# A change to a kernel

A Trainium2 kernel in raw Bass. Each change is traced through the code before it is run; then its result is given, and at the end why.

## The inputs

From the reference program:

~~~python
D_MODEL = 2048
BATCH = 1
SEQ = 256
DEPTH = 1
HEAD_DIM = 64
MIX_WIDTH = D_MODEL
SWA_WIDTH = 3 * MIX_WIDTH // 8
SWA_HEADS = SWA_WIDTH // HEAD_DIM
SWA_KV_HEADS = SWA_HEADS // 3
SWA_GROUP = SWA_HEADS // SWA_KV_HEADS
WINDOW = 128
SWA_BLOCK = 128
REL_BUCKETS = 32
REL_MAX_DIST = 128
GLA_WIDTH = 3 * MIX_WIDTH // 8
GLA_HEADS = 4
GLA_DV = GLA_WIDTH // GLA_HEADS
GLA_DK = GLA_DV // 2
GLA_LOWRANK = 16
GLA_CHUNK = 64
GATE_NORMALIZER = 16.0
GATE_LOG_MIN = -1.0
SB_WIDTH = MIX_WIDTH - SWA_WIDTH - GLA_WIDTH
SB_HEADS = SB_WIDTH // HEAD_DIM
SB_BLOCK = 128
D_FF = 4 * D_MODEL
RMS_EPS = 1e-6
NEG_INF = -1e30
PROJ_SIZES = (
    SWA_WIDTH, SWA_KV_HEADS * HEAD_DIM, SWA_KV_HEADS * HEAD_DIM,
    GLA_HEADS * GLA_DK, GLA_HEADS * GLA_DK, GLA_WIDTH, GLA_WIDTH, GLA_LOWRANK,
    SB_WIDTH, SB_WIDTH, SB_WIDTH,
)
PROJ_WIDTH = sum(PROJ_SIZES)
CTX_LEN = 256
GRID_W = 64
N_MIXERS = 3
MIXER_NA = 0
MIXER_GMLP = 1
MIXER_CONV = 2
NA_HEADS = 16
WIN_H = 8
WIN_W = 16
def setup_inputs(seed=0):
    out = dict(first_inputs(seed))
    for name, value in second_inputs(seed + 1).items():
        if name != "x":
            out[name + "_2"] = value
    return out
def setup_inputs(seed=0):
    import zlib
    import numpy as np
    out = dict(_drawn_inputs(seed))
    spreads = {}
    factors = {'swa_sinks': 4.052,
     'gla_gate_b': 4.154,
     'gla_norm': 3.685,
     'sb_out_norm': 2.789,
     'norm_mix_g_2': 8.0,
     'b_ada_2': 3.089,
     'na_q_g_2': 8.0,
     'na_k_g_2': 8.0,
     'na_rpb_2': 8.0,
     'ffn_conv_b_2': 27.274,
     'norm_ffn_g_2': 5.202}
    for name, (base, spread) in spreads.items():
        noise = np.random.default_rng([zlib.crc32(name.encode()), seed]).standard_normal(out[name].shape)
        drawn = base * np.exp(spread * noise) if base else spread * noise
        out[name] = __import__('jax').numpy.asarray(drawn.astype(out[name].dtype))
    for name, factor in factors.items():
        out[name] = (out[name] * factor).astype(out[name].dtype)
    return out
~~~

## The kernel

This version passes the check below. Parts that the changes do not touch are left out, as marked.

~~~python
import math
from contextlib import ExitStack, contextmanager
import numpy as np
import concourse.bass as bass
from concourse import mybir
F32 = mybir.dt.float32
F32R = mybir.dt.float32r
ACT = mybir.ActivationFunctionType
ALU = mybir.AluOpType
AXX = mybir.AxisListType.X
P = 128
S = 256
RT = S // P
D = 2048
KC = D // P
HD = 64
SWA_W = 768
DK, DV, LR, CH = 96, 192, 16, 64
SB_W = 512
NH, NHD = 16, 128
GRID, WIN_W = 64, 16
FFN = 5504
FC = FFN // P
EPS = 1e-6
NEG = -1e30
ADA_W = 768
TAIL_W = 384
ADA_N = 8
CTX_G = 3
PANELS_IN = [
    ("Q0", 0, 384), ("Q1", 384, 384), ("KV", 768, 512), ("CQ", 3600, 512), ("CK", 4112, 512), ("CV", 4624, 512),
    ("GQ", 1280, 384), ("BV0", 2048, 400), ("GK", 1664, 384), ("BV1", 2432, 384), ("BR0", 2816, 384),
    ("BR1", 3200, 384),
]
ORDER_OUT, EARLY = [0, 1, 2, 6, 7, 3, 4, 5], 6
RING = 4
U_IN = 0
BIAS_U = 24
U_OUT = U_IN + 8 * len(PANELS_IN)
U_MLP = U_OUT + 8 * 4
U_NA = U_MLP + 8 * 32
U_WO = U_NA + 12 * 8
U_FFN = U_WO + 8 * 4
U_LAST = U_FFN + 2 * 96
U_DOWN = U_LAST + 4 * 8 + 2 * 8
CONST = {}
_at = 0
for _name, _w in (("ident", 128), ("ones", 128), ("namask", 64), ("tri", 128), ("strict", 128), ("negstrict", 128),
                  ("swamask", 256), ("glamask", 128), ("reset", 256), ("bucket", 256)):
    CONST[_name] = (_at, _at + _w)
    _at += _w
NCONST = _at
def shape_constants():
    c = np.zeros((P, NCONST), np.float32)
    p, f = np.arange(P)[:, None], np.arange(P)[None, :]
    def put(name, v):
        a, b = CONST[name]
        c[:v.shape[0], a:b] = v
    put("ident", (p == f).astype(np.float32))
    put("ones", np.ones((P, P), np.float32))
    put("tri", (p >= f).astype(np.float32))
    put("strict", (p < f).astype(np.float32))
    put("negstrict", np.where(p < f, 0.0, NEG).astype(np.float32))
    put("swamask", np.concatenate([np.where(f > p, 0.0, NEG), np.where(f <= p, 0.0, NEG)], 1).astype(np.float32))
    qc, kc = np.arange(P)[:, None] % GRID, np.arange(GRID)[None, :]
    first = np.clip(qc - WIN_W // 2, 0, GRID - WIN_W)
    put("namask", np.where((kc >= first) & (kc < first + WIN_W), 0.0, NEG).astype(np.float32))
    put("glamask", ((p // CH == f // CH) & (p <= f)).astype(np.float32))
    put("reset", np.broadcast_to((np.arange(S) % CH != 0).astype(np.float32), (P, S)))
    dist = (-np.arange(S)) % P
    ratio = np.log(np.maximum(dist, 1).astype(np.float32) / np.float32(16)) / np.float32(math.log(128 / 16))
    large = np.minimum(16 + (ratio * np.float32(16)).astype(np.int32), 31)
    bucket = np.where(dist < 16, dist, large)
    put("bucket", (np.arange(32)[:, None] == bucket[None, :]).astype(np.float32))
    return c
COLS0 = [("norm_mix", 0, 16), ("norm_mlp", 16, 16), ("norm_mix_g_2", 32, 16), ("norm_ffn_g_2", 48, 16),
         ("c_2", 64, 16), ("c_ctx_2", 80, 16)]
R_MIXG, R_QG, R_KG = 96, 112, 113
C_ADAB, C_GATEB, C_CONV = 114, 210, 214
NCOLS = C_CONV + 4 * 2 * FC
NROWS_DMA = 2 + 8 + 8
AHEAD = 2
NA_SCALE = float(NHD) ** -0.5
# ... lines 84 to 90 stand in the diff
    def mark(self, ins):
        ins.then_inc(self.sem, 1)
        self.n += 1
    def wait(self, back=0):
        value = self.n - back
        for var, per in self.turns:
            value = var * per + value
        self.eng.wait_ge(self.sem, value)
    def done(self, ins):
        self.mark(ins)
        self.wait()
    @contextmanager
    def loop(self, start, end, per):
        enter = self.n
        self.n = enter - start * per
        at = self.n
        with self.eng.Fori(start, end) as var:
            self.turns.append((var, per))
            yield var
            self.turns.pop()
        assert self.n - at == per, f"{self.n - at} steps in a turn"
        self.n = enter + (end - start) * per
def program(nc, t, out):
    ctx = ExitStack()
    with ctx:
        def sb(name, shape, dt=F32):
            return ctx.enter_context(nc.sbuf_tensor(name, shape, dt))
        def sem(name):
            return ctx.enter_context(nc.semaphore(name))
        raw = sb("raw", [P, RING, 1024])
        whi = sb("whi", [P, RING, 1024], F32R)
        wlo = sb("wlo", [P, RING, 1024], F32R)
        act2 = sb("act2", [P, 2, KC, 2 * S], F32R)
        ahi, alo = act2[:, 0], act2[:, 1]
        both = act2.rearrange("p h k t -> p h (k t)")
        def own_rows(h, c, t0, n):
            return act2[:, h, c, S + t0:S + t0 + n]
        def ctx_rows(h, c, t0, n):
            at = (512 * c + 512) % (512 * KC)
            return both[:, h, at + t0:at + t0 + n]
        x = sb("x", [P, RT, D])
        cols = sb("cols", [P, NCOLS])
        mods = sb("mods", [P, 96])
        modc = sb("modc", [P, 48])
        cond = sb("cond", [P, 32])
        stat = sb("stat", [P, 168])
        psq, rms2 = sb("psq", [P, RT, 4]), sb("rms2", [P, RT])
        fsq, fsum, frms = sb("fsq", [P, 4, 4]), sb("fsum", [P, 4]), sb("frms", [P, 3, RT])
        acc3 = sb("acc3", [P, TAIL_W])
        tabp = acc3[:, 0:P]
        dec = sb("dec", [P, 16])
        nst = sb("nst", [P, 48])
        coefs = sb("coefs", [P, 48])
        ones_r = sb("ones_r", [P, P], F32R)
        with nc.sbuf_tensor("cst", [P, NCONST], F32) as cst, nc.sbuf_tensor("arena", [P, 17152], F32) as arena:
            pass
        first_dead = CONST["tri"][0]
        sb("kept_consts", [P, first_dead])
        nsq_hi = sb("nsq_hi", [P, 1024], F32R)
        sb("other_areas", [P, NCONST - first_dead - 1024 + 9472])
        nsq_lo = sb("nsq_lo", [P, 1024], F32R)
        sb("last_areas", [P, 17152 - 9472 - 1024])
        ps = ctx.enter_context(nc.psum_tensor("ps", [P, 8, 512], F32))
        G = [ps[:, 0:2, :], ps[:, 2:4, :]]
        Gf = [g.rearrange("p a b -> p (a b)") for g in G]
        X = [ps[:, 4 + b, :] for b in range(4)]
        Z = [ps[:, 4 * q:4 * q + 4, :] for q in range(2)]
        ADA_AT = [ps[:, 3, :], ps[:, 7, :]]
        GD = [ps[:, 4 * q:4 * q + 2, :] for q in range(2)]
        X01 = ps[:, 4:6, :].rearrange("p a b -> p (a b)")
        def C(name):
            return cst[:, CONST[name][0]:CONST[name][1]]
        def area(first, *shape):
            n = int(np.prod(shape))
            v = arena[:, first:first + n]
            if len(shape) == 1:
                return v
            names = "abcd"[:len(shape)]
            return v.rearrange(f"p ({' '.join(names)}) -> p {' '.join(names)}",
                               **{names[i]: shape[i] for i in range(len(shape) - 1)})
# ... lines 171 to 258 left out
        ada_done, ada_mm, ada_col = sem("ada_done"), sem("ada_mm"), sem("ada_col")
# ... lines 260 to 406 left out
        def _(pool):
# ... lines 408 to 470 left out
            with pool.Fori(1, ADA_N - 1) as s:
# ... lines 472 to 494 left out
            for e, steps in ((4, (0, 1)), (5, (2, 3)), (6, (4, 5)), (7, (6, 7))):
                ada_load(ADA_N - 1, e)
# ... lines 497 to 972 left out
        def _(dve):
# ... lines 974 to 1291 left out
            def mlp_half(g, up, cx, last=False):
                s = g * 2 + (0 if up else 1)
                for i in range(2):
                    u0 = g * 64 + (16 * i + (U_MLP if up else U_MLP + 32))
                    for j in range(4, 20):
# ... lines 1297 to 1301 left out
                        slot = 16 * i + j - 4
                        ada_slot(s, [k for k in range(16) if 27 * k // 15 == slot], cx)
# ... lines 1304 to 1321 left out
            def ada_out_wide(s, cx, s_at):
# ... lines 1323 to 1325 left out
                dve.tensor_copy(mods[:, bass.ds(s * 6, 6)], ADA_AT[s_at][:, 0:6]).then_inc(ada_col, 1)
# ... lines 1327 to 1350 left out
            dve.wait_ge(ada_col, 2 * CTX_G)
# ... lines 1352 to 1355 left out
                                         op0=ALU.add, op1=ALU.mult).then_inc(coef_ok, 1)
            dve.wait_ge(ctx_rs, 1)
            dve.tensor_reduce(ssum[:, 10:12], fsq[:, 0:2, 0:2], AXX, ALU.add).then_inc(ctx_rs, 1)
            dve.wait_ge(ctx_rs, 3)
            dve.tensor_scalar(ctxr[:, 1, :], ctxr[:, 1, :], rstd[:, 11:12], None, ALU.mult).then_inc(ctx_ok, 1)
            mlp_half(3, True, False)
            dve.wait_ge(nf_in, 16)
            mlp_half(3, False, False, True)
            cs3 = slice(1536, D)
            for r in range(RT):
                ins = dve.tensor_tensor(xs[:, r, cs3], x[:, r, cs3], nfin[:, cs3], ALU.mult)
                if r == 0:
                    ins.then_inc(y_ok, 1)
                else:
                    own.done(ins)
            own.done(dve.tensor_tensor_reduce(ps[:, 3, :], xs[:, 1, cs3], xs[:, 1, cs3], 1.0, 0.0, ALU.mult, ALU.add, fsq[:, 3, 3:4]))
            dve.wait_ge(fsq_ok, 1)
            own.done(dve.tensor_reduce(fsum[:, :], fsq[:, :, :], AXX, ALU.add))
            own.done(dve.tensor_scalar(frms[:, 0, :], fsum[:, 0:2], EPS / D, EPS * EPS, ALU.mult, ALU.add))
            dve.scalar_tensor_tensor(out=frms[:, 0, :], in0=fsum[:, 2:4], scalar=1.0 / D, in1=frms[:, 0, :],
                                     op0=ALU.mult, op1=ALU.add).then_inc(fvar_ok, 1)
            def scale_piece(c, dst, src, by):
                cs = slice(512 * c, 512 * c + 512)
                dve.tensor_scalar(dst[:, 1, cs], src[:, 1, cs], by, None, ALU.mult).then_inc(xs_v, 1)
            dve.wait_ge(coef_ok, 2)
            dve.wait_ge(frms_ok, 1)
            scale_piece(0, xs, xs, frms[:, 1, 1:2])
            scale_piece(1, xs, xs, frms[:, 1, 1:2])
            split(U_NA, 3)
            turn_step(4, 0)
            scale_piece(2, xs, xs, frms[:, 1, 1:2])
            turn_step(4, 1)
            scale_piece(3, xs, xs, frms[:, 1, 1:2])
            for at in range(2, 8):
                turn_step(4, at)
            def residual_row(r):
                if r == 0:
                    dve.wait_ge(r1_ok, 1)
                own.done(dve.scalar_tensor_tensor(out=x[:, r, :], in0=x[:, r, :], scalar=frms[:, 2, r:r + 1], in1=nfin,
                                                  op0=ALU.mult, op1=ALU.mult))
                if r == 1:
                    dve.sem_inc(x2_ok, 1)
            def spread_early(m):
                if m in (1, 2):
                    residual_row(m - 1)
                if m == 3:
                    dve.wait_ge(ada_col, ADA_N)
                    dve.tensor_tensor(mods[:, 32:48], mods[:, 32:48], cols[:, C_ADAB + 32:C_ADAB + 48], ALU.add)\
                        .then_inc(gate_ok, 1)
            KG, QG = cols[:, R_KG:R_KG + 1], cols[:, R_QG:R_QG + 1]
            def attend_v(i, m, lag=0):
                if m < 4:
                    a = i * 4 + (m - 4)
                    hh, qb = m // 2, m % 2
                    if m == 0:
                        dve.wait_ge(eh_ok, i)
                    dve.wait_ge(n_s, a + 1)
                    dve.wait_ge(n_tr, a + (AHEAD - 1))
                    v = pr[:, m % 2, :]
                    e0 = GRID * (2 - 2 * qb)
                    own.mark(dve.scalar_tensor_tensor(out=v[:, 0:S], in0=X[1][:, 0:S], scalar=NA_SCALE,
                                                      in1=eh[:, hh, e0:e0 + S], op0=ALU.mult, op1=ALU.add))
                    dve.tensor_scalar(v[:, S:2 * S], X[1][:, S:2 * S], NA_SCALE, None, ALU.mult).then_inc(n_t, 1)
                    dve.wait_ge(n_t, a + (1 + AHEAD))
                    own.done(dve.tensor_reduce(nst[:, m:m + 1], v, AXX, ALU.max))
                    dve.tensor_scalar(nst[:, 4 + m:5 + m], nst[:, m:m + 1], -1.0, None, ALU.mult).then_inc(n_nm, 1)
                    dve.wait_ge(n_p, a + 1)
                    own.done(dve.reciprocal(nst[:, 12 + m:13 + m], nst[:, 8 + m:9 + m]))
                    dve.tensor_scalar(v, v, nst[:, 12 + m:13 + m], None, ALU.mult).then_inc(n_pn, 1)
                if m - lag in (3, 5):
                    hh = (m - lag - 3) // 2
                    dve.wait_ge(n_o, i * 4 + (m - lag - 5 + AHEAD))
                    dve.tensor_copy(oT[:, bass.ds(i * 2 + (hh - 2), 1), :], X[3][:, 0:S].unsqueeze(1)).then_inc(n_oc, 1)
            def norm(i, r):
                dve.wait_ge(n_rs, i * 6 + (2 * r + 2 + AHEAD))
                if r < 2:
                    dve.scalar_tensor_tensor(out=kT[:, r, :], in0=Gf[0][:, 512 * r:512 * r + 512], scalar=KG,
                                             in1=nrs[:, 512 * r:512 * r + 512], op0=ALU.mult, op1=ALU.mult)\
                        .then_inc(n_norm, 1)
                else:
# ... lines 1436 to 1443 stand in the diff
                    q = kk // 4
                    if k % 4 == 0:
                        dve.wait_ge(ada_in[q % 2], i * 64 + (16 * 16 + 16 * (q // 2) - 16))
                    ins = ada_term(s, k, ada2[:, q % 2, k % 4, :], (acc3[:, :], acc2)[s], 0, k == 0)
                    if k % 4 == 3:
                        ins.then_inc(ada_done, 1)
                        dve.wait_ge(ada_done, i * 8 + (64 + q - 3))
                    else:
                        own.done(ins)
            def ada_out(i, s):
                dve.wait_ge(ada_mm, i * 2 + (ADA_N + s))
                dve.tensor_copy(mods[:, bass.ds(i * 6 + (45 + 3 * s), 3)], X[1][:, 4 * s:4 * s + 3]).then_inc(ada_col, 1)
            def na_turn(i, first):
                u0 = i * 12 + U_NA
                for m in range(12):
                    if m == 0 and not first:
                        ada_out(i - 1, 1)
                    if not (first and m == 0):
                        split(u0, m + 3)
                    if m in (5, 9):
                        w = 1024 if m == 5 else 512
                        dve.wait_ge(n_sqa, i * 2 + (1 if m == 5 else 2))
                        dve.tensor_tensor(nsq_lo[:, 0:w], nsq[:, 0:w], f(nsq_hi[:, 0:w]), ALU.subtract).then_inc(n_sq, 1)
                    if first:
                        spread_early(m)
                        ada_terms(i, FIRST_TERMS.get(m, ()))
                    else:
                        attend_v(i, m)
                        ada_tail(i, m)
                    if m in (6, 7):
                        norm(i, m - 6)
                    if m == 10:
                        norm(i, 2)
                        if not first:
                            ada_out(i, 0)
            na_turn(0, True)
            with own.loop(1, 8, NA_OWN) as i:
                na_turn(i, False)
            ada_out(7, 1)
            split(U_WO, 3)
            for m in range(7):
                attend_v(8, m, 1)
                if m < 6:
                    split(U_WO, 4 + m)
            dve.wait_ge(a_lo, OT_AT + 14)
            dve.wait_ge(a_hi, OT_AT + 16)
            dve.tensor_tensor(alo[:, 14:16, S:2 * S], oT[:, 14:16, :], f(ahi[:, 14:16, S:2 * S]), ALU.subtract)\
                .then_inc(a_lo, 2)
            def ffn_gate(j):
                if 11 <= j < 19:
                    ada_terms(8, range(2 * j - 22, 2 * j - 20))
                if j == 21:
                    ada_out(8, 0)
                    dve.wait_ge(ada_col, ADA_N + 16)
                    own.done(dve.tensor_tensor(mods[:, 48:96], mods[:, 48:96], cols[:, C_ADAB + 48:C_ADAB + 96], ALU.add))
                    dve.scalar_tensor_tensor(out=coefs[:, 32:48], in0=mods[:, 64:80], scalar=1.0, in1=cols[:, 48:64],
                                             op0=ALU.add, op1=ALU.mult).then_inc(coef_ok, 1)
                if 22 <= j < 26:
                    b = j - 22
                    for c in range(4 * b, 4 * b + 4):
                        own.mark(dve.tensor_scalar(gdiag2[:, P * c:P * c + P], ident, mods[:, 80 + c:81 + c], None, ALU.mult))
                    own.wait()
                    dve.sem_inc(gb_ok, 1)
            def add_gated(n, q, used, done, count, gate, acc=G):
                dve.wait_ge(unit_used, used)
                gg = gate[:, bass.ds(n * 512, 512)].unsqueeze(1).to_broadcast([P, RT, 512])
                v = x[:, :, bass.ds(n * 512, 512)]
                tt = tmp.rearrange("p (r n) -> p r n", r=RT)
                dve.tensor_tensor(tt, acc[q], gg, ALU.mult).then_inc(done, 1)
                dve.wait_ge(done, count)
                own.done(dve.tensor_tensor(v, v, tt, ALU.add))
            def add_last(q, used, done):
                dve.wait_ge(unit_used, used)
                tt = tmp.rearrange("p (r n) -> p r n", r=RT)
                cs = slice(1536, D)
                own.mark(dve.tensor_tensor(tt[:, 0, :], G[q][:, 0, :], gb[:, cs], ALU.mult))
                dve.tensor_tensor(tt[:, 1, :], G[q][:, 1, :], gb[:, cs], ALU.mult).then_inc(done, 1)
                own.wait()
                dve.tensor_tensor(x[:, 0, cs], x[:, 0, cs], tt[:, 0, :], ALU.add).then_inc(x4_ok, 1)
                dve.wait_ge(done, D_WO[q])
# ... lines 1524 to 1625 left out
        def _(pe):
# ... lines 1627 to 1918 left out
            def ctx_step(at):
                if at == 0:
                    pe.wait_ge(ctx_ok, 2)
                if at == 1:
                    pe.wait_ge(ada_col, ADA_N - 1)
# ... lines 1924 to 1931 left out
            def mlp_turn(g, cx, first=False, last=False):
                for i in range(2):
                    for q in range(2):
                        pe.wait_ge(drained[q], g * 4 + (i + D_OUT[q]))
                        if i == 0 and not first:
                            pe.wait_ge(ada_col, g * 2 + (q - 1))
# ... lines 1938 to 1964 left out
            def own_steps(steps):
                for at in steps:
                    if at == 0:
                        pe.wait_ge(ada_col, ADA_N)
# ... lines 1969 to 2003 left out
            def attend_p(i, m, lag=0):
                if m < 4:
# ... lines 2006 to 2010 left out
                    if m == 0:
                        pe.wait_ge(ada_col, i * 2 + (ADA_N - 1))
# ... lines 2013 to 2019 left out
                        pe.wait_ge(n_rs, i * 6 + AHEAD)
                    for k in range(4):
                        ins = pe.transpose(X[2][:, P * k:P * k + P], pr[:, T % 2, P * k:P * k + P], ident)
                    ins.then_inc(n_tr, 1)
                if 2 <= m - lag <= 5:
                    T = m - 2 - lag
                    hh, qb = T // 2, T % 2
                    a = i * 4 + (T - 4)
                    pe.wait_ge(n_pt, a + (1 + AHEAD))
                    if T == 0:
                        pe.wait_ge(drained[1], i + D_MLP[1])
                    if qb == 0:
                        pe.wait_ge(n_oc, i * 2 + (hh - 2 + AHEAD))
                    for k in range(4):
                        ins = pe.matmul(X[3][:, P * qb:P * qb + P], vv[:, k, NHD * hh:NHD * hh + NHD], pT[:, T % 2, P * k:P * k + P],
                                        start=(k == 0), stop=(k == 3))
                    ins.then_inc(n_o, 1)
            def norm_sums(i, r):
                pe.wait_ge(n_sq, i * 2 + (1 if r < 2 else 2))
                pe.wait_ge(n_pt, i * 4 + AHEAD)
                pe.wait_ge(n_rs, i * 6 + (2 * r + AHEAD))
                cs = slice(512 * (r % 2), 512 * (r % 2) + 512)
                pe.matmul(X[2], ones_r[:, :], nsq_hi[:, cs], start=True, stop=False)
                pe.matmul(X[2], ones_r[:, :], nsq_lo[:, cs], start=False, stop=True).then_inc(n_nsum, 1)
            def na_turn(i, first):
                u0 = i * 12 + U_NA
                if first:
                    first_keys()
                for m in range(4 if first else 0, 12):
                    part = m // 4
                    j = m % 4
                    wh, wl = (v[:, m % RING, :].rearrange("p (k n) -> p k n", n=256) for v in (whi, wlo))
                    if m == 0:
                        pe.wait_ge(n_norm, i * 3 + (AHEAD - 1))
                    if m == 4:
                        pe.wait_ge(n_norm, i * 3 + AHEAD)
                    if m == 8:
                        pe.wait_ge(drained[1], i + D_MLP[1])
                    pe.wait_ge(lo_done, u0 + (m + 1))
                    for kk in range(4):
                        k = 4 * j + kk
                        st, sp_ = k == 0, k == KC - 1
                        if part == 0 and sp_:
                            for c in range(2):
                                cs = slice(P * c, P * c + P)
                                for rows_, at in ((own_rows, 0), (ctx_rows, S)):
                                    for y, (a, b) in enumerate(terms(wh[:, kk, cs], wl[:, kk, cs], rows_(0, k, 0, S),
                                                                     rows_(1, k, 0, S), True)):
                                        ins = pe.matmul(G[0][:, c, at:at + S], a, b, start=False, stop=y == 2,
                                                        skip_group_check=True)
                        elif part == 0:
                            for c in range(2):
                                cs = slice(P * c, P * c + P)
                                for y, (a, b) in enumerate(terms(wh[:, kk, cs], wl[:, kk, cs], both[:, 0, 512 * k + S:512 * k + 3 * S],
                                                                 both[:, 1, 512 * k + S:512 * k + 3 * S], True)):
                                    ins = pe.matmul(G[0][:, c, :], a, b, start=st and y == 0, stop=False, skip_group_check=True)
                        elif part == 1:
                            for c in range(2):
                                cs = slice(P * c, P * c + P)
                                for y, (a, b) in enumerate(terms(wh[:, kk, cs], wl[:, kk, cs], own_rows(0, k, 0, S), own_rows(1, k, 0, S), True)):
                                    ins = pe.matmul(X[0][:, S * c:S * c + S], a, b, start=st and y == 0 and c == 0,
                                                    stop=sp_ and y == 2, skip_group_check=True)
                        else:
                            for r in range(4):
                                rows_ = ctx_rows if r >= 2 else own_rows
                                for y, (a, b) in enumerate(terms(wh[:, kk, :], wl[:, kk, :], rows_(0, k, P * (r % 2), P),
                                                                 rows_(1, k, P * (r % 2), P), False)):
                                    ins = pe.matmul(Gf[1][:, S * r:S * r + S], a, b, start=st and y == 0 and r % 2 == 0,
                                                    stop=sp_ and y == 2, skip_group_check=True)
                    ins.then_inc(unit_used, 1)
                    if first and m == 5:
                        pe.wait_ge(gate_ok, 1)
                        pe.wait_ge(a_lo, OT_AT)
                        pe.transpose(X[1][0:KC, 0:P], mods[:, 32:48], ident).then_inc(gate_turned, 1)
                    if not first:
                        attend_p(i, m)
                    if m in (6, 7):
                        norm_sums(i, m - 6)
                    if m == 9 and not first:
                        ada_sums(acc3, X[1], (ada_done, i * 8 + 64))
# ... lines 2100 to 2105 stand in the diff
                na_turn(i, False)
            attend_p(8, 0, 1)
            for n in range(4):
                q = n % 2
                pe.wait_ge(drained[q], n // 2 + D_NA[q])
                for j in range(8):
                    if n == 0:
                        pe.wait_ge(a_lo, OT_AT + 2 * j + 2)
                    unit_rows(U_WO, 8 * n + j, q, 2 * j, S)
                    if n == 0 and j < 6:
                        attend_p(8, j + 1, 1)
                    if 8 * n + j == 17:
                        ada_sums(acc3, X[1], (ada_done, 128))
            for b in range(4):
                pe.wait_ge(drained[b // 2], D_WO[b // 2])
                pe.wait_ge(gb_ok, b + 1)
                pe.matmul(ps[:, b, :], ones, gdiag2[:, 512 * b:512 * b + 512], start=True, stop=True).then_inc(gb_mm, 1)
            def ffn_steps(steps):
                for at in steps:
                    turn_rows(5, xs, [(xs_a, 4 + at // 2 + 1), (xs_v, 4 + at // 2 + 1)], at_=(at,))
            def pair_units(u0, nc_, count, first=False):
                for q in range(2):
                    pe.wait_ge(drained[q], count(q))
                    for j in range(8):
                        if first and q == 0:
                            if j in (0, 1, 2, 3):
                                ffn_steps(((0, 1, 2, 3), (4,), (5,), (6, 7))[j])
                            pe.wait_ge(a_lo, TURN_AT[5] + 2 * j + 2)
                            pe.wait_ge(gb_rd, 4)
                        unit_merged(u0, 8 * q + j, q, nc_, 2 * j)
            def ffn_group(g, first):
                if first:
                    pair_units(U_FFN, 4, lambda q: D_WO[q], True)
                with pe.Fori(1 if first else 0, 4) as n:
                    pair_units(g * 96 + n * 16 + U_FFN, 4, lambda q: g * 6 + n + D_WO[q])
                with pe.Fori(0, 2) as n:
                    for q in range(2):
                        pe.wait_ge(drained[q], g * 6 + n + (D_WO[q] + 4))
                        for j in range(8):
                            if q == 0 and j == 0:
                                pe.wait_ge(f_h, g * 12 + (9 + AHEAD))
                            if q == 0 and j == 6:
                                pe.wait_ge(f_h, g * 12 + (12 + AHEAD))
                            unit_rows(g * 96 + n * 16 + (U_FFN + 64), 8 * q + j, q, 2 * j, S, acc=GD)
            ffn_group(0, True)
            ffn_group(1, False)
            with pe.Fori(0, 2) as n:
                pair_units(n * 16 + U_LAST, 4, lambda q: n + D_F1[q])
            pair_units(U_LAST + 32, 3, lambda q: 2 + D_F1[q])
            for n in range(4):
                pe.wait_ge(drained[n % 2], D_F1[n % 2] + 3 + n // 2)
                for j in range(6):
                    if n == 0 and j == 0:
                        pe.wait_ge(f_h, 30 + AHEAD)
                    if n == 0 and j == 4:
                        pe.wait_ge(f_h, 33 + AHEAD)
                    if n == 3 and j >= 3:
                        if j == 5:
                            last_units(U_DOWN, ((21, 6, 2), (22, 8, 2), (23, 10, 1)), GD[1], S, 10)
                    else:
                        unit_rows(U_DOWN, 6 * n + j, n % 2, 2 * j, S, kc=11, kper=1 if j == 5 else 2, acc=GD)
_INS = ["x", "norm_mix", "w_in", "swa_sinks", "rel_bias", "gla_gate_w", "gla_gate_b", "gla_norm", "swa_out_norm",
        "sb_out_norm", "w_out", "norm_mlp", "w_mlp_in", "w_mlp_out", "norm_final", "c_2", "ctx_2", "c_ctx_2",
        "norm_mix_g_2", "norm_ffn_g_2", "w_ada_2", "b_ada_2", "na_w_qkv_2", "na_q_g_2", "na_k_g_2", "na_rpb_2",
        "na_w_o_2", "ffn_w_up_2", "ffn_conv_w_2", "ffn_conv_b_2", "ffn_w_down_2"]
def kernel(**inputs):
    import concourse.bacc as bacc
    from concourse.bass_utils import run_bass_kernel_spmd
    nc = bacc.Bacc("TRN2", target_bir_lowering=False, num_devices=1)
    arrays, tensors = {}, {}
    for name in _INS + ["consts"]:
        a = shape_constants() if name == "consts" else np.ascontiguousarray(inputs[name])
        arrays[f"in_{name}"] = a
        tensors[name] = nc.dram_tensor(f"in_{name}", a.shape, mybir.dt.from_np(a.dtype), kind="ExternalInput").ap()
    out = nc.dram_tensor("out_x", (1, S, D), F32, kind="ExternalOutput").ap()
    program(nc, tensors, out)
    return run_bass_kernel_spmd(nc, [arrays], core_ids=[0]).results[0]["out_x"]
~~~

## The check

Each version is built for the chip and then run in the instruction-level simulator with its race detector on. The run must end, and the outputs must be finite and agree with the reference within bounds. A version can fail by a data race, a semaphore race, a deadlock, NaN or inf, wrong values, a read of memory that it has not written, or a refusal by the build. The simulator fills memory that was never written with NaN and refuses most reads of bytes that still belong to an earlier tile. The race detector takes semaphore waits and drains, with what follows from them, as order. Queue order serves between TensorE's matmuls and transposes, except in the row-tile case below; on another engine it does not order a compute instruction's write after an earlier compute instruction's read, whatever the distance. It also counts as data races, when nothing orders them, two engines on one PSUM bank and 32-partition quadrant, reads included; two matmuls from different row tiles of one tiling mode into one bank and quadrant; and two Pool instructions in which different Q7 cores both read or both write the same 16 partitions, the cores being counted from each operand's start partition. A wait on an engine's compute instruction covers its earlier compute instructions. Most reads of SBUF or PSUM bytes last written under another tensor's name are refused, padding included.

## Change 1, to the kernel above

~~~diff
--- before.py
+++ after.py
@@ -84,7 +84,7 @@
 NA_OWN = 36
 TURN_AT = [0, KC, 2 * KC, 3 * KC, 4 * KC, 6 * KC]
 OT_AT = 5 * KC
-FIRST_TERMS = {7: range(16, 19), 8: range(19, 23), 9: range(23, 27), 10: range(27, 30), 11: range(30, 32)}
+FIRST_TERMS = {7: range(16, 19), 8: range(19, 23), 9: range(23, 27), 10: range(27, 32)}
 class Steps:
     def __init__(self, eng, sem):
         self.eng, self.sem, self.n, self.turns = eng, sem, 0, []
@@ -1436,8 +1436,8 @@
                     dve.scalar_tensor_tensor(out=qT.rearrange("p a b -> p (a b)"), in0=X[0], scalar=QG,
                                              in1=nrs[:, 0:512], op0=ALU.mult, op1=ALU.mult).then_inc(n_norm, 1)
             def ada_tail(i, slot):
-                ada_terms(i, [3 * slot + c for c in range(3)] if slot < 4 else [8 + slot] if slot < 8 else
-                          [16 + 4 * (slot - 8) + c for c in range(4)])
+                ada_terms(i, [3 * slot + c for c in range(3)] if slot < 4 else [4 + 2 * slot, 5 + 2 * slot] if slot < 8 else
+                          [20 + 4 * (slot - 8) + c for c in range(4)] if slot < 11 else [])
             def ada_terms(i, ks):
                 for kk in ks:
                     s, k = divmod(kk, 16)
@@ -2100,6 +2100,7 @@
                     if m == 10:
                         norm_sums(i, 2)
                     if m == 11:
+                        pe.wait_ge(ada_col, i * 2 + ADA_N)
                         ada_sums(acc2, X[1][:, 4:8], (ada_done, i * 8 + (64 + 4)))
             na_turn(0, True)
             with pe.Fori(1, 8) as i:
~~~

### Trace

1. The diff, hunk by hunk.
   - `FIRST_TERMS`: in turn 0, DVE terms 30 and 31 move from slot 11 to slot 10.
   - `ada_tail`: in turns 1..7, slots 4..7 take two terms each, slots 8..10 take four, and slot 11 takes none. This touches `ada2`, `acc3`, `acc2`, `ada_in`, `ada_done` and `own`.
   - PE `na_turn`, m == 11: a new wait, `ada_col >= i * 2 + ADA_N`, before `ada_sums` into `X[1][:, 4:8]` (bank 5).

2. Are all terms still covered once and in order? Turn 0: 16-18, 19-22, 23-26, 27-31, so 16..31. Turns 1..7: slots 0-3 give 0..11. Slot 4 gives 12,13, slot 5 gives 14,15, slot 6 gives 16,17 and slot 7 gives 18,19. Slots 8, 9, 10 give 20-23, 24-27, 28-31. None is lost or repeated, and `k == 0` still opens each accumulator at terms 0 and 16.

3. Does `NA_OWN = 36` still hold? Of 32 terms, 8 use `ada_done`, leaving 24 `own` steps. `attend_v` adds one mark and two dones on each of four slots, 12 in all. The sum is 36, so the loop's assertion closes.

4. `ada_done` values: turn 0 ends at 68, from q=7 giving 64+7-3. In turn 1, q=0 gives 69, q=3 gives 72 and q=7 gives 76. PE waits for 72 at m=9 and 76 at m=11 through `(ada_done, i * 8 + 64)` and `+ (64 + 4)`. Turn 7 ends at 124, and the tail's q=3 reaches 128, which `ada_sums(acc3, X[1], (ada_done, 128))` expects. The values agree.

5. Is bank 5 still protected at m=11? Formerly the last acc2 term stood in slot 11, after `ada_out(i, 0)` of slot 10, so `ada_done` also ordered the copy out of `X[1]`. Now 76 can be reached before that copy. The new wait must replace that order. `ada_col` enters turn 0 at 8. Turn 1, m=0 copies `ada_out(0, 1)`, giving 9, and m=10 copies `ada_out(1, 0)`, giving 10. The wait at i=1 is 10. At i=4 the copies give 15 and 16, and the wait is 16. At i=7 they give 21 and 22, and the wait is 22. The increment is attached to `tensor_copy` itself, so the Trainium skill's rule on engine-attached completion makes it a completion signal. That closes the collision.

6. Can the new wait deadlock? For i=0 it needs 8, and DVE already waits for that in `spread_early(3)`. For i=1, `ada_out(1, 0)` waits for `ada_mm` 10, which belongs to PE's m=9 sum. That sum needs `ada_done` 72, produced in DVE slot 5. `norm(i, 2)`, ahead of the copy, depends on PE's `norm_sums(i, 2)` at m=10. Both lie before PE m=11. DVE `split(u0, 13)` reuses the ring slot of unit 9, also before m=11. There is no cycle in the printed lines.

7. Is acc2 overwritten too early at slot 6? PE last read it at m=11 of the previous turn. DVE m=0 runs `ada_out(i - 1, 1)`, which waits `ada_mm`, so that read has ended. For acc3, the m=9 read is followed by `ada_out(i, 0)` before the next turn's term 0. acc2's address is left out. DVE slot 5 has waited for `n_o` through `i * 4 + 2`, which at i=1 is 6, so attention products are complete before slot 6.

8. Does the earlier 72 let PE write `X[1]` too soon at m=9? The score reads by DVE are in m<4, ahead of slot 5, and an instruction's wait covers its earlier ones. Closed. In turn 0 the gate transpose is also in `X[1]`. Its reader is left out. PE has waited for `n_rs` 6 at m=10, but how that reader stands to it is not printed.

9. `ada2` chunks: q=3 ends at slot 5, q=4 spans slots 6 and 7, and q=5..7 use slots 8..10. `ada_in[q % 2]` is waited for at each chunk's first term, and the split q=4 keeps its buffer until term 19 increments `ada_done`. The issuer's loop is left out, so its placement against the earlier slots cannot be traced. No printed line places a needed load behind DVE's later slots.

10. RAW between terms across slots 6 and 7: term 17 uses `own.done`, which waits before term 18, so intervening splits and `norm(i, 0)` do not matter.

11. The riskiest access is the m=11 write to bank 5 beside the DVE copy of `X[1][:, 0:3]`. `pe.wait_ge(ada_col, i * 2 + ADA_N)` closes it. Accumulator reuse and counts hold. The remaining doubt is the unseen chunk issuer and turn 0's gate reader. The forecast is a pass.

Verdict before the run: it passes the check (chance of passing: 82 in 100).

### Result

The version passed the check.

## Why change 1 passed

A near version failed with a data race:

~~~text
PsumBankConflict: PSUM bank conflict (core 0): PE WRITE(ps) and the earlier DVE READ(ps) both use PSUM bank 5, partitions 0-31, and nothing orders them: the earlier instruction is DVE instruction #1132 and engine PE is only synchronized with DVE instructions through #1130.
Prior Instruction I-6561 : DVE TensorCopy out=[dt.float32@mods_set:R[DVE_tmp_6566][[96, 128], [1, 3]]] in=[dt.float32@ps_set+2560:[[4096, 128], [1, 3]]]  update:S[ada_col]++1
[cut]
~~~

From that version to this one:

~~~diff
--- before.py
+++ after.py
@@ -2101,4 +2101,5 @@
                         norm_sums(i, 2)
                     if m == 11:
+                        pe.wait_ge(ada_col, i * 2 + ADA_N)
                         ada_sums(acc2, X[1][:, 4:8], (ada_done, i * 8 + (64 + 4)))
             na_turn(0, True)
~~~

The change moves the last four terms of turns 1..7, kk = 28..31, from slot 11 to slot 10. In DVE's `na_turn`, `ada_tail(i, m)` comes before `ada_out(i, 0)` at m == 10. So `ada_done` reaches `i * 8 + 68` before DVE copies `X[1][:, 0:3]` out of bank 5. In the kernel before the change, slot 11's terms followed that copy, and PE's wait for `ada_done` therefore covered it.

PE's `ada_sums(acc2, X[1][:, 4:8], ...)` uses other columns of the same bank. The deciding rule, stated by the check and by the Trainium skill's PSUM page, is that two engines may not be unordered on one bank and quadrant.

The near version lacks `pe.wait_ge(ada_col, i * 2 + ADA_N)`. Its message names a PE write and the DVE TensorCopy from `ps_set+2560`. Since 2560 is 5 × 512, that is column 0 of `X[1]`, the source of `ada_out(i, 0)`. The copy is #1132 and PE knew DVE only through #1130. The update `S[ada_col]++1` belongs to the copy itself. With the wait, i = 1 needs 10, which exactly that copy supplies, and i = 7 needs 22. The copy's own input needs `ada_mm` 10, given by PE at m == 9, so no cycle forms.

On a chip. No chip run of this version is shown, and a pass in the simulator leaves that open.

The trace in hindsight. The forecast was right. Step 5 decided it: it found that `ada_done` no longer covers the copy and counted `ada_col` to 10, 16 and 22. The recount gives terms 0..31 once each, 24 + 12 = 36 own steps, and `ada_done` at 68, 76, 124 and 128. Steps 7, 8 and 9 rested partly on left-out lines: acc2's address, the gate transpose's reader and the `ada2` chunk issuer. Step 7's use of the `n_o` wait to free acc2's bytes was a guess about what they alias. The pass settles these three doubts for the simulator only.

To carry over. When work that ends in a semaphore increment is moved earlier on its engine, list the instructions it used to follow and now precedes, and check whether another engine's wait on that semaphore was also ordering their PSUM bank reads, even at disjoint columns.
